# A change to a kernel

A Trainium2 kernel in raw Bass. Each change is traced through the code before it is run; then its result is given, and at the end why.

## The inputs

From the reference program:

~~~python
D_MODEL = 1024
BATCH = 1
SEQ = 256
DEPTH = 2
N_EVEN = (DEPTH + 1) // 2
N_ODD = DEPTH // 2
D_PLE = 256
D_FF = 2816
EPS = 1e-6
N_NORMS = 5
NEG_BIG = -1e30
F_MIN = 1e-6
LB_MAX = 0.999
A_HEADS = 8
A_HEAD_DIM = 64
A_WIDTH = A_HEADS * A_HEAD_DIM
A_CHUNK = 128
B_HEADS = 4
B_KEY_DIM = 128
B_VAL_DIM = 128
B_KW = B_HEADS * B_KEY_DIM
B_VW = B_HEADS * B_VAL_DIM
B_CHUNK = 64
EVEN_IN = 2 * A_WIDTH + 2 * B_KW + 2 * B_VW
EVEN_OUT = A_WIDTH + B_VW
C_HEADS = 8
C_NOPE = 128
C_ROPE = 64
C_V = 128
C_QK = C_NOPE + C_ROPE
Q_LORA = 384
KV_LORA = 256
ODD_IN = Q_LORA + KV_LORA + C_ROPE
ATTN_BLOCK = 128
ROPE_THETA = 10000.0
ATTN_SCALE = C_QK ** -0.5
DEPTH_2 = 1
ATTN_HEADS = 6
ATTN_HEAD_DIM = 64
ATTN_WIDTH = ATTN_HEADS * ATTN_HEAD_DIM
MOBA_BLOCK = 256
MOBA_TOPK = 3
MOBA_QUERY_CHUNK = 64
SSD_HEADS = 6
SSD_HEAD_DIM = 64
SSD_WIDTH = SSD_HEADS * SSD_HEAD_DIM
SSD_GROUPS = 2
SSD_STATE = 128
SSD_CONV = 4
SSD_CHUNK = 128
XBC_WIDTH = SSD_WIDTH + 2 * SSD_GROUPS * SSD_STATE
def setup_inputs(seed=0):
    out = dict(first_inputs(seed))
    for name, value in second_inputs(seed + 1).items():
        if name != "x":
            out[name + "_2"] = value
    return out
def setup_inputs(seed=0):
    import zlib
    import numpy as np
    out = dict(_drawn_inputs(seed))
    spreads = {}
    factors = {'gmlp_v_norm': 8.0,
     'gmlp_b_s': 8.0,
     'hgrn_out_norm': 8.0,
     'mla_q_a_norm': 8.0,
     'mla_kv_a_norm': 8.0,
     'mla_q_norm': 8.0,
     'mla_k_norm': 8.0,
     'conv_b_2': 7.12,
     'd_skip_2': 23.657,
     'ssd_norm_2': 15.111,
     'norm_ffn_2': 2.918,
     'norm_mix_2': 3.086,
     'dt_bias_2': 2.812,
     'a_log_2': 3.428,
     'pool_scale_2': 8.0}
    for name, (base, spread) in spreads.items():
        noise = np.random.default_rng([zlib.crc32(name.encode()), seed]).standard_normal(out[name].shape)
        drawn = base * np.exp(spread * noise) if base else spread * noise
        out[name] = __import__('jax').numpy.asarray(drawn.astype(out[name].dtype))
    for name, factor in factors.items():
        out[name] = (out[name] * factor).astype(out[name].dtype)
    return out
~~~

## The kernel

This version passes the check below. Parts that the changes do not touch are left out, as marked.

~~~python
import math
from contextlib import ExitStack
import concourse.bass as bass
from concourse import mybir
class Steps:
    def __init__(self, sem, names, calls=1):
        self.sem, self.names, self.calls, self.said = sem, names, calls, 0
    def after(self, name, call=0):
        return call * len(self.names) + self.names.index(name) + 1
    def done(self, instruction, name, call=0):
        self.said += 1
        assert self.said == self.after(name, call), (name, self.names[(self.said - 1) % len(self.names)])
        instruction.then_inc(self.sem, 1)
def build_block(nc, io, out):
    f32, f32r, i32 = mybir.dt.float32, mybir.dt.float32r, mybir.dt.int32
    ALU, ACT, AX = mybir.AluOpType, mybir.ActivationFunctionType, mybir.AxisListType
    P = 128
    T, D = io["x"].shape[1:]
    TT = T // P
    KT = D // P
# ... lines 21 to 28 left out
    PLAN = ["ffn", "even", "ffn", "ple", "ffn", "mla", "ffn", "ple", "hybrid", "ffn"]
# ... lines 30 to 48 left out
    with ExitStack() as stack:
# ... lines 50 to 58 left out
        hth = sb("hth", [P, KT, T], f32r)
        htl = sb("htl", [P, KT, T], f32r)
# ... lines 61 to 94 left out
        def bank(b, w=512):
            return ps[:, b, 0:w]
# ... lines 97 to 102 left out
        weights_used = sem("weights_used")
# ... lines 104 to 110 left out
        x_ready = sem("x_ready")
        half_ready = sem("half_ready")
# ... lines 113 to 117 left out
        cols_high = sem("cols_high")
# ... lines 119 to 159 left out
        def split_high(act, n):
            if n < 2:
                act.wait_ge(first_loaded[n], 32)
                nc.scalar.activation(first_part(wh, n, 0), first_part(raw, n, 0), ACT.Copy).then_inc(first_high, 1)
                act.wait_ge(raw_loaded[n], 32)
                nc.scalar.activation(first_part(wh, n, 1), first_part(raw, n, 1), ACT.Copy).then_inc(high_ready, 1)
# ... lines 166 to 194 left out
        def product(o, xh, xl, a, b, first, last):
            nc.tensor.matmul(o, xh, b, start=first, stop=False)
            nc.tensor.matmul(o, xh, a, start=False, stop=False)
            return nc.tensor.matmul(o, xl, a, start=False, stop=last)
        def by_rows(outs, k, n, kk, w, first, last, off=0, cols_n=None):
            c = cols_n or w
            a, b = wh[:, n % RING, kk * w + off:kk * w + off + c], wl[:, n % RING, kk * w + off:kk * w + off + c]
            for tt in range(TT):
                m = product(outs[tt], hth[:, k, tt * P:(tt + 1) * P], htl[:, k, tt * P:(tt + 1) * P], a, b, first, last)
            return m
        def by_columns(o, k, n, kk, w, off, first, last):
            c = kk * w + off
            a, b = wh[:, n % RING, c:c + P], wl[:, n % RING, c:c + P]
            nc.tensor.matmul(o, b, hth[:, k, :], start=first, stop=False)
            nc.tensor.matmul(o, a, hth[:, k, :], start=False, stop=False)
            return nc.tensor.matmul(o, a, htl[:, k, :], start=False, stop=last)
        def project_out(pe, s, c, n, by_halves=True, rest=None, order=(0, 1, 2, 3)):
            for j in range(4):
# ... lines 213 to 217 left out
                for i, (kk, half, tt) in enumerate(pieces):
                    k, at = 2 * order[j] + kk, kk * D + half * 512
                    m = product(bank(4 + 2 * tt + half), hth[:, k, tt * P:(tt + 1) * P], htl[:, k, tt * P:(tt + 1) * P],
                                wh[:, (n + j) % RING, at:at + 512], wl[:, (n + j) % RING, at:at + 512], j + kk == 0, j + kk == 4)
                    if j == 3 and i == 3:
                        m.then_inc(half_ready if by_halves else tile_ready, 1)
# ... lines 224 to 264 left out
        def turn_x(pe, s, b, to):
            if s == 0:
                pe.wait_ge(x_loaded, 16 * TT)
            else:
                pe.wait_ge(x_ready, 4 * (s - 1) + (3 + b // 2 if PLAN[s - 1] == "ple" else 2 * (b // 2 + 1)))
            turn_bank(b, KT, x, to)
        def turn_act(act, s, c, n_k, gain=None, banks=(0, 1, 2, 3), dst=None, part=None, order=(0, 1, 2, 3)):
            dst = hth if dst is None else dst
            for i in range(*(part or (0, (n_k + 1) // 2))):
                b = order[i]
                act.wait_ge(turned, bank_base[s][c] + i + 1)
                for k in range(2 * b, min(2 * b + 2, n_k)):
                    o = (k % 2) * T
                    g = 1.0 if gain is None else cols[:, gain + k:gain + k + 1]
                    m = nc.scalar.activation(dst[:, k, :], ps[:, banks[b], o:o + T], ACT.Copy, scale=g)
                m.then_inc(cols_high, 1)
        def turn_dve(dve, s, c, n_k, gain=None, banks=(0, 1, 2, 3), dst=None, dst_h=None, part=None, order=(0, 1, 2, 3)):
            dst = htl if dst is None else dst
            dst_h = hth if dst_h is None else dst_h
            for i in range(*(part or (0, (n_k + 1) // 2))):
                b = order[i]
                dve.wait_ge(cols_high, bank_base[s][c] + i + 1)
                for k in range(2 * b, min(2 * b + 2, n_k)):
                    o = (k % 2) * T
                    g = 1.0 if gain is None else cols[:, gain + k:gain + k + 1]
                    m = nc.vector.scalar_tensor_tensor(out=dst[:, k, :], in0=ps[:, banks[b], o:o + T], scalar=g,
                                                       in1=dst_h[:, k, :].bitcast(f32), op0=ALU.mult, op1=ALU.subtract)
                m.then_inc(cols_low, 1)
        def turn_tile(pe, s, tt, u):
            pe.wait_ge(x_ready, 4 * (s - 1) + 2 * tt + u + 1)
# ... lines 295 to 297 left out
        def tile_act(act, s, tt, u, gain):
            act.wait_ge(turned, bank_base[s][0] + 2 * tt + u + 1)
            for k in range(4 * u, 4 * u + 4):
                m = nc.scalar.activation(hth[:, k, tt * P:(tt + 1) * P], ps[:, 4 + 2 * tt + u, (k % 4) * P:(k % 4 + 1) * P], ACT.Copy,
                                         scale=cols[:, gain + k:gain + k + 1])
            m.then_inc(cols_high, 1)
        def tile_dve(dve, s, tt, u, gain):
            dve.wait_ge(cols_high, bank_base[s][0] + 2 * tt + u + 1)
            for k in range(4 * u, 4 * u + 4):
                m = nc.vector.scalar_tensor_tensor(out=htl[:, k, tt * P:(tt + 1) * P], in0=ps[:, 4 + 2 * tt + u, (k % 4) * P:(k % 4 + 1) * P],
                                                   scalar=cols[:, gain + k:gain + k + 1], in1=hth[:, k, tt * P:(tt + 1) * P].bitcast(f32),
# ... lines 309 to 312 left out
        def norm_act(act, s, gain, banks=(0, 1, 2, 3)):
            if s == 0:
                turn_act(act, s, 0, KT, gain, banks, part=(0, 1))
                act_ahead.through(act, 0)
                turn_act(act, s, 0, KT, gain, banks, part=(1, 3))
                act_ahead.through(act, 1)
                turn_act(act, s, 0, KT, gain, banks, part=(3, 4))
            elif gain is not None:
                turn_act(act, s, 0, KT, gain, banks, part=(0, 2))
                act_ahead.through(act, base[s] + 1)
                turn_act(act, s, 0, KT, gain, banks, part=(2, 4))
            if s == 0:
                act.wait_ge(x_loaded, 16 * TT)
            else:
                act.wait_ge(x_ready, 4 * s)
# ... lines 328 to 330 left out
        def norm_tiles_act(act, s, gain):
            for u in range(2):
                tile_act(act, s, 1, u, gain)
            nc.scalar.activation(xn[:, 1, :], x[:, 1, :], ACT.Square, scale=1 / math.sqrt(D),
                                 accum_out=mean_sq[:, 1:2]).then_inc(sq_ready, 1)
        def norm_pool(pool, s):
            for tt in range(TT):
                pool.wait_ge(sq_ready, TT * s + tt + 1)
# ... lines 339 to 344 stand in the diff
                dve_ahead.through(dve, 0)
                turn_dve(dve, s, 0, KT, gain, banks, part=(1, 3))
# ... lines 347 to 353 stand in the diff
            eng.wait_ge(rstd_ready, TT * (s + 1))
        def rms_diagonals(dve, s, r):
            rms(dve, s)
# ... lines 357 to 368 left out
        def add_result(dve, s, scale):
            following = base[s] + SLOTS_OF[PLAN[s]]
            dve_ahead.through(dve, following)
            for half in range(2):
                if half == 0:
                    dve.wait_ge(half_ready, len([p for p in PLAN[:s] if p != "ple"]) + 1)
                else:
                    dve.wait_ge(weights_used, base[s] + SLOTS_OF[PLAN[s]])
                for tt in range(TT):
# ... lines 378 to 383 stand in the diff
            d = w_down.rearrange("(k p) n -> p k n", p=P)
            def gate_up(slot, half, c0):
                v = raw_view(slot, 4, 2 * HC)
# ... lines 387 to 391 left out
            for j in range(2):
                if n == 0:
                    for i, (part, loaded) in enumerate(((slice(0, 2), first_loaded[j]), (slice(2, 4), raw_loaded[j]))):
                        for dst, src in gate_up(j, j, 0):
                            sp.dma_start(dst[:, part, :], src[:, part, :]).then_inc(loaded, 16)
# ... lines 397 to 409 left out
        def ffn_pe(pe, n, s, f):
            def gate_up(place, k, b=0):
                m = by_rows([bank(b), bank(b + 1)], k, place, k % 4, 2 * HC, k == 0, k == KT - 1)
                if k % 4 == 3:
                    m.then_inc(weights_used, 1)
            def down(place, first, last, halfway=None):
# ... lines 416 to 419 left out
                for i, (kk, tt, half) in enumerate(pieces):
                    at = kk * D + half * 512
                    m = product(bank(4 + 2 * tt + half), h[:, tt, kk * P:(kk + 1) * P], l[:, tt, kk * P:(kk + 1) * P],
# ... lines 423 to 426 left out
                    elif last and i == 3:
                        m.then_inc(half_ready, 1)
# ... lines 429 to 431 left out
            def turn_product(b=2):
                for tt in range(TT):
                    for kk in range(2):
                        at = tt * HC + kk * P
# ... lines 436 to 443 stand in the diff
                for b in range(4):
                    if s == 0 and b % 2 == 0:
                        for _ in range(8 if b == 0 else 0):
# ... lines 447 to 453 left out
                    if b == 0 and s > 0:
                        turn_x(pe, s, 2, FFN_BANKS[2])
                        turn_x(pe, s, 3, FFN_BANKS[3])
            def first_by_tiles(pe):
                turn_tile(pe, s, 0, 0)
                turn_tile(pe, s, 0, 1)
                for tt in range(TT):
                    for u in range(2):
# ... lines 462 to 464 left out
                        for kk in range(4):
                            k, at = 4 * u + kk, kk * 2 * HC
                            m = product(bank(tt), hth[:, k, tt * P:(tt + 1) * P], htl[:, k, tt * P:(tt + 1) * P],
                                        wh[:, r, at:at + 2 * HC], wl[:, r, at:at + 2 * HC], k == 0, k == KT - 1)
# ... lines 469 to 516 left out
        def ffn_act(act, n, s, f):
# ... lines 518 to 528 left out
            def high(c):
                act.wait_ge(blocks_moved, c * 16 + f * (NCH - 2) * 16)
                nc.scalar.activation(prod_tiles(prod_h), moved_tiles, ACT.Copy).then_inc(prod_high, 1)
            def high_turned(i, b, to):
                act.wait_ge(prod_turned, 2 * f + i)
                nc.scalar.activation(to[:, :, :], bank(b).rearrange("p (t k) -> p t k", t=TT), ACT.Copy)\
                  .then_inc(prod_high, 1)
            def split(c, j):
# ... lines 537 to 539 left out
                nc.scalar.activation(wh[:, r, :], raw[:, r, :], ACT.Copy).then_inc(high_ready, 1)
            if after_ple(s):
                norm_tiles_act(act, s, FFN_GAIN[f])
            else:
                norm_act(act, s, FFN_GAIN[f], FFN_BANKS)
# ... lines 545 to 571 left out
            if s + 1 in ple_of:
                turn_act(act, s + 1, 0, 2, dst=p_high, banks=(3,))
            act_ahead.before(act, n + FFN_SLOTS - 1)
        def ffn_dve(dve, n, s, f):
# ... lines 576 to 585 left out
            def low(c):
                dve.wait_ge(prod_high, c + (f * NCH + 1))
                nc.vector.tensor_tensor(prod_tiles(prod_l), moved_tiles, prod_tiles(prod_h).bitcast(f32),
                                        ALU.subtract).then_inc(prod_low, 1)
# ... lines 590 to 598 left out
            if after_ple(s):
                for u in range(2):
                    tile_dve(dve, s, 1, u, FFN_GAIN[f])
            else:
                norm_dve(dve, s, FFN_GAIN[f], FFN_BANKS)
# ... lines 604 to 629 left out
        FFN_BANKS = (2, 3, 4, 6)
# ... lines 631 to 633 left out
        FFN_GAIN = [GAINS, GAINS + 2 * KT, GAINS + 5 * KT, GAINS + 7 * KT, FFN2]
        fs = {s: PLAN[:s].count("ffn") for s in range(len(PLAN))}
# ... lines 636 to 705 left out
        def ple_act(act, s, l):
# ... lines 707 to 719 left out
            def squares(tt):
                act.wait_ge(ple_vector.sem, ple_vector.after(f"product{tt}", l))
# ... lines 722 to 742 left out
        def ple_dve(dve, s, l):
# ... lines 744 to 750 left out
            def gain(tt):
                dve.wait_ge(ple_vector.sem, ple_vector.after(f"product{tt}", l))
                ple_vector.done(nc.vector.tensor_tensor(gained[:, tt, :], xn[:, tt, :], gain_row[:, :], ALU.mult), f"gained{tt}", l)
            def add(tt):
                dve.wait_ge(ple_rstd.sem, ple_rstd.after(f"rstd{tt}", l))
                dve.wait_ge(ple_vector.sem, ple_vector.after(f"gained{tt}", l))
                for half in range(2):
                    o = slice(half * 512, (half + 1) * 512)
                    nc.vector.scalar_tensor_tensor(out=x[:, tt, o], in0=gained[:, tt, o], scalar=ple_rs[:, tt:tt + 1],
                                                   in1=x[:, tt, o], op0=ALU.mult, op1=ALU.add).then_inc(x_ready, 1)
# ... lines 761 to 842 left out
        def even_pe(pe, s):
# ... lines 844 to 855 left out
            for b in range(4):
                turn_x(pe, s, b, b)
# ... lines 858 to 903 left out
            def under_g(k):
# ... lines 905 to 913 left out
                if k == 5:
# ... lines 915 to 917 left out
                    turn_bank(0, KT, xn, TURN_BANKS[0])
                    turn_bank(1, KT, xn, TURN_BANKS[1])
# ... lines 920 to 938 left out
            def out_piece(k, tt, half):
                r, at = (n + 12 + k // 2) % RING, (k % 2) * D + half * 512
                return product(bank(4 + 2 * tt + half), hth[:, k, tt * P:(tt + 1) * P], htl[:, k, tt * P:(tt + 1) * P],
                               wh[:, r, at:at + 512], wl[:, r, at:at + 512], k == 0, k == KT - 1)
# ... lines 943 to 946 left out
            out_piece(0, 0, 0)
            turned_by(pe, s, 1, 2)
            out_piece(0, 0, 1)
            output(1)
            pe.wait_ge(EV_ACT.sem, EV_ACT.after("g"))
            for tt, k in ((1, 0), (0, 1), (1, 1)):
                for half in range(2):
                    m = out_piece(k, tt, half)
            m.then_inc(weights_used, 1)
            for j in range(1, 4):
                take_slot(pe, n + 12 + j)
                turned_by(pe, s, 1, j + 1)
                pieces = [(kk, half, tt) for kk in range(2) for half in range(2) for tt in range(TT)]
# ... lines 960 to 965 stand in the diff
                        turn_bank(2, KT, xn, TURN_BANKS[2])
                        turn_bank(3, KT, xn, TURN_BANKS[3])
                    if j == 3 and i == 3:
                        m.then_inc(half_ready, 1)
                m.then_inc(weights_used, 1)
        def even_act(act, s):
            n = base[s]
            act.wait_ge(x_ready, 4 * (s - 1))
            act.dma_start(e_w, io["gmlp_w_s"][0].rearrange("h t s -> t h s")).then_inc(w_loaded, 16)
            norm_act(act, s, GAINS + KT)
# ... lines 976 to 996 left out
            EV_ACT.done(scaled_rows(e_v, 4, ACT.Copy), "v")
# ... lines 998 to 1001 left out
            EV_ACT.done(nc.scalar.activation(e_wt, ps[:, 2:4, :], ACT.Copy), "w_cols")
            act_ahead.through(act, n + 10)
            act.wait_ge(EV_PE.sem, EV_PE.after("keys_turned"))
            EV_ACT.done(nc.scalar.activation(e_keys, ps[:, 1:3, :], ACT.Copy), "keys")
# ... lines 1006 to 1009 left out
            turn_act(act, s, 1, KT, part=(0, 2), banks=TURN_BANKS)
# ... lines 1011 to 1013 left out
            for tt in range(TT):
                act.wait_ge(EV_PE.sem, EV_PE.after(f"o{tt}"))
                EV_ACT.done(nc.scalar.activation(e_o[:, tt, :], bank(2 + tt), ACT.Copy), f"o_copied{tt}")
# ... lines 1017 to 1020 left out
            turn_act(act, s, 1, KT, part=(2, 4), banks=TURN_BANKS)
# ... lines 1022 to 1042 left out
        def even_dve(dve, s):
            n = base[s]
            norm_dve(dve, s, GAINS + KT)
# ... lines 1046 to 1159 left out
        MH, NOPE, ROPE, QL, KVL = 8, 128, 64, 384, 256
# ... lines 1161 to 1165 left out
        m_qr = ar(TT * MH * ROPE, "p (t h d) -> p t h d", t=TT, h=MH)
        m_k = ar(TT * MH * NOPE, "p (t h d) -> p t h d", t=TT, h=MH)
        m_krot = ar(TT * MH * ROPE, "p (t h d) -> p t h d", t=TT, h=MH)
        m_v = ar(TT * MH * NOPE, "p (t h d) -> p t h d", t=TT, h=MH)
        m_qt = ar(MH * T, "p (h t) -> p h t", h=MH)
        m_kt = ar(MH * T, "p (h t) -> p h t", h=MH)
        m_qrt = ar(MH // 2 * T, "p (h t) -> p h t", h=MH // 2)
        m_krt = ar(MH // 2 * T, "p (h t) -> p h t", h=MH // 2)
# ... lines 1174 to 1180 left out
        m_ss = ar(2 * TT * MH, "p (a t h) -> p a t h", a=2, t=TT)
        m_rs = ar(2 * TT * MH, "p (a t h) -> p a t h", a=2, t=TT)
# ... lines 1183 to 1191 left out
        m_ksq = xn[:, :, :].rearrange("p t (h d) -> p t h d", h=MH)
        ML_PE = Steps(sem("mla_pe"), ["k_turned0", "k_rope_turned0", "q_turned0", "scores0", "scores1", "q_turned1", "k_turned1",
# ... lines 1194 to 1196 left out
                      + [v for h in range(3, MH) for v in [f"turned{h}", f"rows_turned{h - 1}"] + [f"scores{h + 2}"] * (h + 2 < MH)
                         + [f"output{h}"]] + [f"rows_turned{MH - 1}"])
        ML_ACT = Steps(sem("mla_act"), ["sin", "c0", "c_sq_q", "c1", "c_sq_kv", "q0", "q_sq0", "k0", "k_sq0", "v0", "v1", "q1", "k_sq1",
                                        "q_sq1", "k_cols0", "q_cols0", "q2", "q_sq2", "q_cols1", "probs0", "q3", "probs1", "columns0",
                                        "k_cols1", "q_cols2", "q_cols3", "columns1", "row_high0", "probs2", "q_sq3"]
                       + [v for h in range(2, MH) for v in [f"columns{h}", f"row_high{h - 1}"] + [f"probs{h + 1}"] * (h + 1 < MH)]
                       + [f"row_high{MH - 1}"])
        ML_DVE = Steps(sem("mla_dve"), ["angles", "k_rotated", "q_rope0", "q_squares0", "k_squares0", "k_scaled0", "k_rope0", "k1",
# ... lines 1205 to 1208 left out
                       + [v for h in range(3, MH) for v in [f"row_low{h - 1}"] + [f"max{h + 2}"] * (h + 2 < MH) + [f"rows{h}"]]
                       + [f"row_low{MH - 1}"])
# ... lines 1211 to 1230 left out
        def mla_pe(pe, s):
# ... lines 1232 to 1236 left out
            for b in range(4):
                turn_x(pe, s, b, b)
            rows_product(pe, n, [bank(4), bank(5)], first_of=s)
            take_slot(pe, n + 2)
            for k in range(KT):
                m = by_rows([bank(6, 192), bank(7, 192)], k, n + 2, k, 192, k == 0, k == KT - 1)
# ... lines 1243 to 1270 left out
            def turn_k(g, banks, rope_bank):
                after_dve(f"k_scaled{g}")
                for h in range(4 * g, 4 * g + 4):
                    for tt in range(TT):
                        at = (h % 2) * T + tt * P
                        m = nc.tensor.transpose(ps[:, banks[h % 4 // 2], at:at + P], m_k[:, tt, h, :], ident[:, :])
# ... lines 1277 to 1322 left out
                m = nc.tensor.matmul(ps[:, 1, P:2 * P], m_probs_t[:, 2 * P:3 * P], m_v[:, 1, h, :], start=False, stop=True)
                ML_PE.done(m, f"output{h}")
            def turn_rows(h):
                after_dve(f"rows{h}")
# ... lines 1327 to 1345 stand in the diff
            after_act("q1")
            q_product(2, n + 7)
            after_act("q_cols0")
            after_dve("q_rope_cols0")
# ... lines 1350 to 1368 left out
            for h in range(2, MH):
# ... lines 1370 to 1373 left out
                else:
                    turn_rows(h - 1)
                    if h + 2 < MH:
                        scores(h + 2)
                out_product(h - 2, 0)
# ... lines 1379 to 1387 stand in the diff
                act.wait_ge(ML_PE.sem, ML_PE.after(name))
            norm_act(act, s, GAINS + (5 + 1) * KT)
            rms(act, s)
# ... lines 1391 to 1394 left out
            ML_ACT.done(scaled_rows(m_c[:, :, 0:512], 4, ACT.Copy), "c0")
            turn_act(act, s, 1, 5, QA, banks=(0, 1, 6), part=(0, 2))
# ... lines 1397 to 1405 left out
            scaled_rows(m_c[:, :, 512:640], 6, ACT.Copy, 128)
            for tt in range(TT):
                m = nc.scalar.activation(m_kr[:, tt, :], ps[:, 6 + tt, 128:192], ACT.Copy, scale=rstd[:, tt:tt + 1])
# ... lines 1409 to 1412 left out
            turn_act(act, s, 1, 5, QA, banks=(0, 1, 6), part=(2, 3))
            def q_rows(c):
                act.wait_ge(weights_used, n + 4 if c == 0 else n + 6 + c)
                for tt in range(TT):
                    m = nc.scalar.activation(m_q[:, tt, 2 * c:2 * c + 2, :], ps[:, Q_BANKS[c] + tt, 0:384].rearrange("p (h d) -> p h d", h=2),
                                             ACT.Copy, scale=m_crs[:, tt:tt + 1])
# ... lines 1419 to 1433 left out
            for tt in range(TT):
                m = nc.scalar.activation(m_k[:, tt, 0:4, :], kv(0)[:, tt, :, 0:NOPE], ACT.Copy, scale=m_crs[:, TT + tt:TT + tt + 1])
# ... lines 1436 to 1438 left out
            for tt in range(TT):
                m = nc.scalar.activation(m_v[:, tt, 0:4, :], kv(0)[:, tt, :, NOPE:2 * NOPE], ACT.Copy, scale=m_crs[:, TT + tt:TT + tt + 1])
# ... lines 1441 to 1443 left out
            for dst, part in ((m_k, slice(0, NOPE)), (m_v, slice(NOPE, 2 * NOPE))):
                m = nc.scalar.activation(dst[:, 0, 4:8, :], kv(4)[:, 0, :, part], ACT.Copy, scale=m_crs[:, TT:TT + 1])
# ... lines 1446 to 1452 left out
            def k_cols(g, b0, b1):
                after_pe(f"k_turned{g}")
                for j, b in enumerate((b0, b1)):
                    m = nc.scalar.activation(m_kt[:, 4 * g + 2 * j:4 * g + 2 * j + 2, :].rearrange("p h t -> p (h t)"), bank(b), ACT.Copy,
                                             scale=cols[:, KN:KN + 1])
                ML_ACT.done(m, f"k_cols{g}")
            def q_cols(c, b):
                after_pe(f"q_turned{min(c, 2)}")
                ML_ACT.done(nc.scalar.activation(m_qt[:, 2 * c:2 * c + 2, :].rearrange("p h t -> p (h t)"), bank(b), ACT.Copy,
# ... lines 1462 to 1468 left out
            def columns(h):
# ... lines 1470 to 1472 left out
                ML_ACT.done(nc.scalar.activation(m_probs_t, bank(0, 3 * P), ACT.Copy), f"columns{h}")
            def row_high(h):
                after_pe(f"rows_turned{h}")
                ML_ACT.done(nc.scalar.activation(hth[:, h, :], ps[:, 1, T:2 * T], ACT.Copy), f"row_high{h}")
# ... lines 1477 to 1494 left out
            for h in range(2, MH):
                columns(h)
                row_high(h - 1)
                if h + 1 < MH:
# ... lines 1499 to 1502 left out
            row_high(MH - 1)
# ... lines 1504 to 1526 left out
        def mla_dve(dve, s):
# ... lines 1528 to 1532 left out
            norm_dve(dve, s, GAINS + (5 + 1) * KT)
# ... lines 1534 to 1543 left out
            rest, part = 2 * math.pi, 6.28125
            for _ in range(3):
                dve_link(dve, nc.vector.scalar_tensor_tensor(out=m_ang, in0=m_n, scalar=-part, in1=m_ang, op0=ALU.mult, op1=ALU.add))
                rest -= part
                part = math.ldexp(round(math.ldexp(rest, 20)), -20) if _ == 0 else rest
# ... lines 1549 to 1664 left out
            for h in range(3, MH):
                row_low(h - 1)
                if h + 2 < MH:
# ... lines 1668 to 1672 left out
            row_low(MH - 1)
# ... lines 1674 to 1719 left out
        HA_ACT = Steps(sem("hyb_attn_act"), ["probs0", "columns0", "probs1", "columns1", "probs2", "columns2", "row_high0", "probs3",
                                             "columns3", "probs4", "columns4", "row_high1", "probs5", "columns5", "ssd_high",
                                             "rest_high"])
        HA_DVE = Steps(sem("hyb_attn_dve"), ["max0", "max1", "max2", "rows0", "max3", "rows1", "y_squares", "max4", "row_low0", "rows2",
                                             "max5", "rows3", "row_low1", "rows4", "y_rows", "rows5", "ssd_low", "rest_low"])
# ... lines 1725 to 1735 left out
        def hybrid_pe(pe, s):
            n = base[s]
            for b in range(4):
                turn_x(pe, s, b, b)
# ... lines 1740 to 1792 left out
            def turn_qk(ks, banks, name):
                for i, k in enumerate(ks):
                    for tt in range(TT):
                        at = (i % 2) * T + tt * P
                        m = nc.tensor.transpose(ps[:, banks[i // 2], at:at + P], h_u[:, tt, k * P:(k + 1) * P], ident[:, :])
# ... lines 1798 to 1820 left out
            turn_qk((4, 5), (2,), "k_turned")
            pe.wait_ge(HY_DVE.sem, HY_DVE.after("pool_low"))
            for g in range(SG):
                c = slice(g * SR * SD, (g + 1) * SR * SD)
# ... lines 1825 to 1833 stand in the diff
            def attn_scores(h):
                for qt in range(TT):
                    c0, w = qt * P, (qt + 1) * P
                    m = nc.tensor.matmul(ps[:, h % 2, c0:c0 + w], hyb_q(h, 0)[:, qt * P:(qt + 1) * P], hyb_q(h, 1)[:, 0:w],
                                         start=True, stop=True)
                HA_PE.done(m, f"scores{h}")
            def attn_turn(h):
                pe.wait_ge(HA_ACT.sem, HA_ACT.after(f"probs{h}"))
# ... lines 1842 to 1844 left out
            def attn_output(h):
                pe.wait_ge(HA_ACT.sem, HA_ACT.after(f"columns{h}"))
                if h in (2, 4):
                    pe.wait_ge(HA_DVE.sem, HA_DVE.after(f"row_low{h // 2 - 1}"))
                elif h > 0:
                    pe.wait_ge(HA_DVE.sem, HA_DVE.after(f"rows{h - 1}"))
# ... lines 1851 to 1857 left out
            def attn_rows(j):
                pe.wait_ge(HA_DVE.sem, HA_DVE.after(f"rows{2 * j + 1}"))
# ... lines 1860 to 1864 left out
            out_piece(6, 0)
# ... lines 1866 to 1869 left out
            out_piece(6, 1)
            attn_turn(0)
            attn_scores(2)
            out_piece(7, 0)
# ... lines 1874 to 1880 left out
            out_piece(7, 1).then_inc(weights_used, 1)
# ... lines 1882 to 1885 left out
            out_piece(0, 0)
# ... lines 1887 to 1889 left out
            out_piece(0, 1)
            attn_output(4)
            attn_turn(5)
            out_piece(1, 0)
            attn_output(5)
            pe.wait_ge(HA_DVE.sem, HA_DVE.after("y_rows"))
            HA_PE.done(turn_rows((4, 5), 0), "ssd_turned")
            out_piece(1, 1).then_inc(weights_used, 1)
            pe.wait_ge(HA_DVE.sem, HA_DVE.after("rows5"))
            HA_PE.done(turn_rows((2, 3), 1), "rest_turned")
            pe.wait_ge(HA_DVE.sem, HA_DVE.after("ssd_low"))
            take_slot(pe, n + 14)
            for k in (4, 5):
                for half in range(2):
                    m = out_piece(k, half)
# ... lines 1905 to 1916 stand in the diff
            HY_ACT.done(nc.scalar.activation(h_ea, a_log[:, :], ACT.Exp), "ea")
            rms(act, s)
            act_ahead.before(act, n + 5)
            act.wait_ge(weights_used, n + 6)
            for tt in range(TT):
                m = nc.scalar.activation(h_prow[:, tt, :], ps[:, 4 + tt, SH:SH + HC], ACT.Copy, scale=rstd[:, tt:tt + 1])
# ... lines 1923 to 1930 left out
            HY_ACT.done(scaled_rows(h_u[:, :, 1024:1536], 0, ACT.Copy), "u2")
# ... lines 1932 to 1934 left out
            nc.scalar.activation(h_xs, ps[:, 2:4, 0:3 * P], ACT.Copy)
            HY_ACT.done(nc.scalar.activation(h_b, ps[:, 2:4, 3 * P:4 * P], ACT.Copy), "xs_rows")
# ... lines 1937 to 1940 left out
            HY_ACT.done(scaled_rows(h_u[:, :, 0:512], 4, ACT.Copy), "u0")
# ... lines 1942 to 1947 left out
            HY_ACT.done(nc.scalar.activation(h_qkt[:, 0:4, :], ps[:, 0:2, :], ACT.Copy), "qk_cols")
            act.wait_ge(weights_used, n + 12)
            HY_ACT.done(scaled_rows(h_u[:, :, 512:1024], 6, ACT.Copy), "u1")
            act.wait_ge(HY_PE.sem, HY_PE.after("pool_turned"))
            HY_ACT.done(nc.scalar.activation(hth[:, 6:8, :].rearrange("p k t -> p (k t)"), bank(3), ACT.Copy), "pool_high")
            act.wait_ge(HY_PE.sem, HY_PE.after("k_turned"))
            HY_ACT.done(nc.scalar.activation(h_qkt[:, 4:6, :].rearrange("p k t -> p (k t)"), bank(2), ACT.Copy), "k_cols")
            act_ahead.through(act, n + 14)
            def probs(h):
                act.wait_ge(HA_DVE.sem, HA_DVE.after(f"max{h}"))
# ... lines 1958 to 1960 left out
                HA_ACT.done(m, f"probs{h}")
            def columns(h):
                act.wait_ge(HA_PE.sem, HA_PE.after(f"turned{h}"))
                HA_ACT.done(nc.scalar.activation(h_probs_t[h % 2], bank(2, 3 * P), ACT.Copy), f"columns{h}")
            def row_high(j):
                act.wait_ge(HA_PE.sem, HA_PE.after(f"rows_turned{j}"))
                HA_ACT.done(nc.scalar.activation(hth[:, j, :], ps[:, 3, T:2 * T], ACT.Copy), f"row_high{j}")
            probs(0)
            for h in range(GH):
                columns(h)
                if h in (2, 4):
                    row_high(h // 2 - 1)
                if h + 1 < GH:
                    probs(h + 1)
                if h == 3:
                    act_ahead.through(act, n + 15)
            act.wait_ge(HA_PE.sem, HA_PE.after("ssd_turned"))
            HA_ACT.done(nc.scalar.activation(hth[:, 4:6, :].rearrange("p k t -> p (k t)"), bank(0), ACT.Copy), "ssd_high")
            act.wait_ge(HA_PE.sem, HA_PE.after("rest_turned"))
            HA_ACT.done(nc.scalar.activation(hth[:, 2:4, :].rearrange("p k t -> p (k t)"), bank(1), ACT.Copy), "rest_high")
            act_ahead.before(act, n + 15)
        def hybrid_pool(pool, s):
            pool_link(pool, nc.gpsimd.memset(h_pw, 0.0))
            for b in range(2):
                pool.dma_start(h_pw[64 * b:64 * b + 64, :, 64 * b:64 * b + 64],
                               io["pool_w_2"][0].rearrange("(a b) c d -> b c a d", b=2)[b]).then_inc(pw_loaded, 16)
# ... lines 1987 to 2004 left out
            pool.wait_ge(HA_DVE.sem, HA_DVE.after("y_squares"))
            pool_link(pool, nc.gpsimd.tensor_scalar(h_yss, h_yss, 1.0 / (SR * SD), EPS, ALU.mult, ALU.add))
            HY_POOL.done(nc.gpsimd.tensor_tensor(h_yrs, h_yss, minus_half[:, 0:4], ALU.pow), "y_rstd")
        def hybrid_dve(dve, s):
# ... lines 2009 to 2107 left out
            def low(k, n_k, src):
                return nc.vector.tensor_tensor(htl[:, k:k + n_k, :].rearrange("p k t -> p (k t)"), src,
                                               hth[:, k:k + n_k, :].bitcast(f32).rearrange("p k t -> p (k t)"), ALU.subtract)
            dve.wait_ge(HY_ACT.sem, HY_ACT.after("pool_high"))
            HY_DVE.done(low(6, 2, bank(3)), "pool_low")
# ... lines 2113 to 2119 left out
            def maxima(h):
# ... lines 2121 to 2129 left out
                HA_DVE.done(nc.vector.tensor_reduce(sm[:, 1:2], pr[:, P:3 * P], AX.X, ALU.max, negate=True), f"max{h}")
            def rows(h):
# ... lines 2132 to 2137 left out
                HA_DVE.done(m, f"rows{h}")
            def row_low(j):
                dve.wait_ge(HA_ACT.sem, HA_ACT.after(f"row_high{j}"))
                HA_DVE.done(low(j, 1, ps[:, 3, T:2 * T]), f"row_low{j}")
# ... lines 2142 to 2152 left out
            HA_DVE.done(nc.vector.tensor_reduce(h_yss, h_ysq.rearrange("p t n -> p (t n)").rearrange("p (n d) -> p n d", d=SR * SD),
# ... lines 2154 to 2164 left out
            HA_DVE.done(nc.vector.tensor_tensor(xn[:, :, 384:768].rearrange("p t (g d) -> p t g d", g=SG),
                                                h_y.rearrange("p t (g d) -> p t g d", g=SG),
                                                repeated(h_yrs.rearrange("p (t g) -> p t g", t=TT), 3, SR * SD), ALU.mult), "y_rows")
            rows(5)
            dve_ahead.through(dve, n + 15)
            dve.wait_ge(HA_ACT.sem, HA_ACT.after("ssd_high"))
            HA_DVE.done(low(4, 2, bank(0)), "ssd_low")
            dve.wait_ge(HA_ACT.sem, HA_ACT.after("rest_high"))
            HA_DVE.done(low(2, 2, bank(1)), "rest_low")
            add_result(dve, s, 1.0)
        def skip(y, xs):
            for tt in range(TT):
                m = nc.vector.tensor_tensor(y[:, tt * SH:(tt + 1) * SH, :], xs[:, tt * SH:(tt + 1) * SH, :],
                                            repeated(d_skip[:, :], 2, SD), ALU.mult)
            return m
# ... lines 2180 to 2203 left out
        def final_dve(dve):
# ... lines 2205 to 2216 left out
            dve.wait_ge(gain_loaded, 16 * (PLAN.count("ple") + 1))
# ... lines 2218 to 2237 left out
        def _(sp):
            for tt in range(TT):
                sp.dma_start(x[:, tt, :], io["x"][0, tt * P:(tt + 1) * P, :]).then_inc(x_loaded, 16)
            for s, name in enumerate(PLAN):
                n, f = base[s], fs[s]
# ... lines 2243 to 2248 left out
                if name == "ple":
                    ple_load(sp, s, ples[s])
                if name == "ffn":
# ... lines 2252 to 2262 left out
        def _(pool):
# ... lines 2264 to 2271 left out
            for s, name in enumerate(PLAN):
# ... lines 2273 to 2281 left out
                if name == "ple":
# ... lines 2283 to 2285 left out
        def _(act):
            load_rows(act, PARAM_ROWS)
            act.wait_ge(cols_turned, 1)
            nc.scalar.activation(cols[:, :], ps[:, 3, 0:ROWS_A], ACT.Copy).then_inc(cols_ready, 1)
            nc.scalar.activation(conv_cols[:, :], ps[:, 3, P:P + ROWS_B], ACT.Copy).then_inc(cols_ready, 1)
# ... lines 2291 to 2293 left out
            for s, name in enumerate(PLAN):
# ... lines 2295 to 2298 left out
                if name == "hybrid":
                    hybrid_act(act, s)
                if name == "ple":
# ... lines 2302 to 2308 stand in the diff
            final_act(act)
        @block.vector
        def _(dve):
            dve.wait_ge(cols_ready, 2)
# ... lines 2313 to 2320 left out
            for s, name in enumerate(PLAN):
# ... lines 2322 to 2329 left out
                if name == "ple":
                    ple_dve(dve, s, ples[s])
                if name == "ffn":
                    ffn_dve(dve, base[s], s, fs[s])
            final_dve(dve)
        @block.tensor
        def _(pe):
# ... lines 2337 to 2343 left out
            for s, name in enumerate(PLAN):
# ... lines 2345 to 2350 left out
                if name == "ple":
                    ple_pe(pe, s, ples[s])
                if name == "ffn":
                    ffn_pe(pe, base[s], s, fs[s])
# ... lines 2355 to 2373 left out
~~~

## The check

Each version is built for the chip and then run in the instruction-level simulator with its race detector on. The run must end, and the outputs must be finite and agree with the reference within bounds. A version can fail by a data race, a semaphore race, a deadlock, NaN or inf, wrong values, a read of memory that it has not written, or a refusal by the build. The simulator fills memory that was never written with NaN and refuses most reads of bytes that still belong to an earlier tile.

## Change 1, to the kernel above

~~~diff
--- before.py
+++ after.py
@@ -339,6 +339,12 @@
                 pool_link(pool, nc.gpsimd.tensor_scalar(mean_sq[:, tt:tt + 1], mean_sq[:, tt:tt + 1], EPS, None, ALU.add))
                 nc.gpsimd.tensor_tensor(rstd[:, tt:tt + 1], mean_sq[:, tt:tt + 1], minus_half[:, 0:1], ALU.pow)\
                   .then_inc(rstd_ready, 1)
+        def turned_ahead(s):
+            return 0 < s < len(PLAN) and PLAN[s] == "ffn" and PLAN[s - 1] != "ple"
+        def turn_ahead(pe, s):
+            if turned_ahead(s):
+                for b in range(2):
+                    turn_x(pe, s, b, FFN_BANKS[b])
         def norm_dve(dve, s, gain, banks=(0, 1, 2, 3)):
             if s == 0:
                 turn_dve(dve, s, 0, KT, gain, banks, part=(0, 1))
@@ -347,7 +353,8 @@
                 dve_ahead.through(dve, 1)
                 turn_dve(dve, s, 0, KT, gain, banks, part=(3, 4))
             else:
-                turn_dve(dve, s, 0, KT, gain, banks, part=(0, 2))
+                if not turned_ahead(s):
+                    turn_dve(dve, s, 0, KT, gain, banks, part=(0, 2))
                 dve_ahead.through(dve, base[s] + 1)
                 turn_dve(dve, s, 0, KT, gain, banks, part=(2, 4))
         def rms(eng, s):
@@ -378,6 +385,8 @@
                     a = x[:, tt, half * 512:(half + 1) * 512]
                     nc.vector.scalar_tensor_tensor(out=a, in0=bank(4 + 2 * tt + half), scalar=scale, in1=a,
                                                    op0=ALU.mult, op1=ALU.add).then_inc(x_ready, 1)
+                if half == 0 and turned_ahead(s + 1):
+                    turn_dve(dve, s + 1, 0, KT, FFN_GAIN[fs[s + 1]], FFN_BANKS, part=(0, 2))
         def ffn_load(sp, n, w_gate, w_up, w_down):
             g = w_gate.rearrange("(k p) n -> p k n", p=P)
             u = w_up.rearrange("(k p) n -> p k n", p=P)
@@ -436,8 +445,9 @@
                         m = nc.tensor.transpose(ps[:, b, at:at + P], prod[:, tt, kk * P:(kk + 1) * P], ident[:, :])
                 m.then_inc(prod_turned, 1)
             def first_by_features(pe):
-                turn_x(pe, s, 0, FFN_BANKS[0])
-                turn_x(pe, s, 1, FFN_BANKS[1])
+                if not turned_ahead(s):
+                    turn_x(pe, s, 0, FFN_BANKS[0])
+                    turn_x(pe, s, 1, FFN_BANKS[1])
                 if s == 0:
                     turn_x(pe, s, 2, FFN_BANKS[2])
                     turn_x(pe, s, 3, FFN_BANKS[3])
@@ -960,6 +970,8 @@
                 if j == 3:
                     pieces.sort(key=lambda v: v[1])
                 for i, (kk, half, tt) in enumerate(pieces):
+                    if j == 3 and i == 7:
+                        turn_ahead(pe, s + 1)
                     m = out_piece(2 * j + kk, tt, half)
                     if j == 1 and i == 3:
                         pe.wait_ge(rows_ready, TT * (call_base[s][1] + 1))
@@ -1327,19 +1339,19 @@
                 for tt in range(TT):
                     m = nc.tensor.transpose(ps[:, 1, T + tt * P:T + (tt + 1) * P], xn[:, tt, h * P:(h + 1) * P], ident[:, :])
                 ML_PE.done(m, f"rows_turned{h}")
-            def out_product(h, half):
+            def out_product(h, half, tts=range(TT)):
                 place = n + 9 + h // 2
                 if half == 0:
                     after_dve(f"row_low{h}")
                     if h % 2 == 0:
                         take_slot(pe, place)
                 at = (h % 2) * D + half * 512
-                for tt in range(TT):
+                for tt in tts:
                     m = product(bank(4 + 2 * tt + half), hth[:, h, tt * P:(tt + 1) * P], htl[:, h, tt * P:(tt + 1) * P],
                                 wh[:, place % RING, at:at + 512], wl[:, place % RING, at:at + 512], h == 0, h == MH - 1)
                 if h == MH - 1 and half == 0:
                     m.then_inc(half_ready, 1)
-                if h % 2 == 1 and half == 1:
+                if h % 2 == 1 and half == 1 and tts[-1] == TT - 1:
                     m.then_inc(weights_used, 1)
             turn_k(0, (2, 3), 4)
             turn_q(0, (5,), 6)
@@ -1379,9 +1391,13 @@
                 output(h)
                 out_product(h - 2, 1)
             turn_rows(MH - 1)
-            for h in (MH - 2, MH - 1):
-                out_product(h, 0)
-                out_product(h, 1)
+            out_product(MH - 2, 0)
+            out_product(MH - 2, 1, (0,))
+            out_product(MH - 1, 0)
+            out_product(MH - 2, 1, (1,))
+            out_product(MH - 1, 1, (0,))
+            turn_ahead(pe, s + 1)
+            out_product(MH - 1, 1, (1,))
         def mla_act(act, s):
             n = base[s]
             def after_pe(name):
@@ -1825,9 +1841,9 @@
                 m = nc.tensor.matmul(ps[:, 3, c], h_c[:, 5 + g, P:T], h_state[:, c], start=True, stop=True)
             HY_PE.done(m, "y")
             OUT_PLACE = {k: n + 12 + OUT_ORDER.index(k // 2) for k in range(KT)}
-            def out_piece(k, half):
+            def out_piece(k, half, tts=range(TT)):
                 at, r = (k % 2) * D + half * 512, OUT_PLACE[k] % RING
-                for tt in range(TT):
+                for tt in tts:
                     m = product(bank(4 + 2 * tt + half), hth[:, k, tt * P:(tt + 1) * P], htl[:, k, tt * P:(tt + 1) * P],
                                 wh[:, r, at:at + 512], wl[:, r, at:at + 512], k == 6, k == 3)
                 return m
@@ -1905,12 +1921,12 @@
             m.then_inc(weights_used, 1)
             pe.wait_ge(HA_DVE.sem, HA_DVE.after("rest_low"))
             take_slot(pe, n + 15)
-            for half in range(2):
-                for k in (2, 3):
-                    m = out_piece(k, half)
-                if half == 0:
-                    m.then_inc(half_ready, 1)
-            m.then_inc(weights_used, 1)
+            out_piece(2, 0)
+            out_piece(3, 0).then_inc(half_ready, 1)
+            out_piece(2, 1)
+            out_piece(3, 1, (0,))
+            turn_ahead(pe, s + 1)
+            out_piece(3, 1, (1,)).then_inc(weights_used, 1)
         def hybrid_act(act, s):
             n = base[s]
             norm_act(act, s, MIX2)
@@ -2302,7 +2318,7 @@
                     ple_act(act, s, ples[s])
                 if name == "ffn":
                     if s == len(PLAN) - 1:
-                        act.wait_ge(x_ready, 4 * s)
+                        act.wait_ge(x_ready, 4 * (s - 1) + 2)
                         act.dma_start(gain_row[:, :], io["norm_final_2"].rearrange("(o n) -> o n", o=1).partition_broadcast(P))\
                            .then_inc(gain_loaded, 16)
                     ffn_act(act, base[s], s, fs[s])
~~~

### Trace

1. The hunks, in order.
- Lines 339 on: new `turned_ahead(s)` and `turn_ahead(pe, s)`; PE transposes x into `FFN_BANKS[0:2]`, which are banks 2 and 3, and raises `turned`.
- `norm_dve`: skips `part=(0, 2)` of `turn_dve` for such a stage.
- `add_result`: after half 0, DVE runs that part for stage s+1, writing `htl[:, 0:4]`, waiting on `cols_high`, raising `cols_low`.
- `first_by_features`: skips the two turns already made.
- `even_pe`: `turn_ahead` before piece 7 of j = 3.
- `out_product` in `mla_pe`: takes `tts`; `weights_used` rises only when the last tt is 1.
- The tail of `mla_pe`: reordered, with `turn_ahead` before the last piece.
- `out_piece` in `hybrid_pe`: takes `tts`.
- The tail of `hybrid_pe`: `turn_ahead` before `out_piece(3, 1, (1,))`.
- ACT block: the `gain_row` wait falls from `4 * s` to `4 * (s - 1) + 2`.

2. Where does it apply? PLAN is ffn, even, ffn, ple, ffn, mla, ffn, ple, hybrid, ffn. An ffn at s > 0 whose predecessor is not ple: s = 2 (after even), s = 6 (after mla), s = 9 (after hybrid). s = 4 follows ple. `turned_ahead(10)` is False by the length test. `FFN_GAIN` and `fs` are defined before the blocks run.

3. The x wait. For s+1 = 9, `turn_x` with b = 0, 1 waits `x_ready` at 4*8 + 2 = 34. `add_result` raises it twice in half 0, after the 32 of earlier stages. Banks 0 and 1 of the turn cover k = 0..3, columns 0..511 of x, exactly half 0. The read is ordered.

4. Can PE wait for ever? DVE half 0 needs `half_ready`, raised before `turn_ahead` in all three tails: even at i == 3, mla at `out_product(7, 0)`, hybrid at `out_piece(3, 0)`. DVE also runs `dve_ahead.through(dve, following)` first. Slot `following` of the ring reuses a place that, with RING at least 2, was released no later than the last slot but one; `weights_used` for that one precedes the tail. RING itself is left out, and so are the bodies behind `through`. Nothing printed closes a cycle there.

5. Can DVE wait for ever? After half 0 it waits `cols_high`, which ACT raises in `norm_act(s + 1)`, after `turned`. At s = 9 ACT would first meet the `gain_row` wait. Had it stayed 36, DVE would never reach half 1. It is now 34, which half 0 supplies. The ring work, then `part=(2, 4)`, comes after. Half 1 waits for all `weights_used` of stage s, which PE gives without further help. The cycle is closed off. The gain row was last read in the ple stage 7, whose DVE work ends before `x_ready` reaches 32, so the earlier DMA is ordered after that read.

6. Counts. `turned`, `cols_high` and `cols_low` each keep one increment per bank in the same order b = 0, 1, 2, 3; only the place in the program moves. In mla, `range(TT)[-1]` is 1, so ordinary calls still raise `weights_used`. The tail raises it once, at `out_product(7, 1, (1,))`; the (6, ...) calls have even h. `half_ready` rises once. The count agrees.

7. PSUM accumulation. Outputs go to banks 4..7. For mla, bank 5 gets h = 6 then 7, and bank 7 gets h = 6 then 7. In hybrid, bank 5 gets k = 2 then 3, and bank 7 gets k = 2 then 3, tt = 1 last. The transposes write banks 2 and 3, so no group's written-bits are cleared, as those clear per 2 KiB bank.

8. Are banks 2 and 3 free? In hybrid, ACT reads `bank(2, 3 * P)` in `columns5` and `ps[:, 3, T:2 * T]` in `row_high1`; both precede ACT's `rest_high`, and the DVE reads precede `rest_low`, which PE awaits. In mla, the last rows and low parts precede `row_low7`, awaited in `out_product(7, 0)`; the score banks are left out. In even, j = 3 waits `turned_by(pe, s, 1, 4)`; `TURN_BANKS` is left out.

9. What does the last piece still read while ACT and DVE write the new columns? Once the turns signal, ACT in `turn_act(... part=(0, 2))` writes `hth[:, 0..3, :]`, and DVE in `turn_dve` writes `htl[:, 0..3, :]`.
- Even: pieces sorted by half are (0,0,0), (0,0,1), (1,0,0), (1,0,1), (0,1,0), (0,1,1), (1,1,0), (1,1,1). Piece 7 has kk = 1, k = 2*3 + 1 = 7. It reads `hth[:, 7]`, disjoint from 0..3. Closed.
- Mla: the last piece is h = 7, reading `hth[:, 7]`. Disjoint. Closed. All earlier k pieces are ahead of the transposes on PE, and the Trainium skill's TensorE page says matmuls complete in program order, so `turned` covers them.

10. Hybrid: the order of k is 6, 7, 0, 1, 4, 5, 2, 3, and the flag `k == 3` marks the stop. The last piece is `out_piece(3, 1, (1,))`, issued after `turn_ahead(pe, s + 1)`. It runs `product(bank(7), hth[:, 3, 128:256], htl[:, 3, 128:256], ...)`: two matmuls loading `hth[:, 3]`, one loading `htl[:, 3]`.

11. Who orders ACT against it? At s = 9, ACT passes `x_ready` >= 34, then `norm_act` goes to `turn_act` with i = 0: waits `turned`, writes `hth[:, 0]` and `hth[:, 1]`. With i = 1 it waits `turned` at `bank_base[9][0] + 2`, raised by the second transpose bank, which PE issues before the last piece. It then writes `hth[:, 2, :]` and `hth[:, 3, :]`. The signal covers PE work up to the transposes, not the following matmuls. No wait on `weights_used` at base[8] + 16 stands before it in the printed path: `act_ahead.through(act, base[s] + 1)` comes after part (0, 2); lines 518 to 528 of `ffn_act` are left out, but a wait there for PE's last increment is not visible.

12. DVE has the same hole. `turn_dve` in `add_result` waits `cols_high` only, then writes `htl[:, 3, :]`, while the third matmul of that piece reads `htl[:, 3, 128:256]`. DVE's wait `weights_used >= base[s] + SLOTS_OF[...]` stands in half 1, after this write. This one has no intervening wait in the printed lines.

13. Weighing. The even and mla tails leave k = 7 for last, and their accesses close on the transposes' in-order signal. The hybrid tail leaves k = 3, inside the range overwritten. The first fault met is the ACT write of `hth[:, 3]`, followed by the DVE write of `htl[:, 3]`, each unordered with PE's reads. Wrong values could follow, but the race detector would report the unordered pair first. The forecast is a data race.

Verdict before the run: it fails with a data race (chance of passing: 4 in 100).

### Result

The version failed with a data race.

~~~text
RaceCondition: Single-core race (core 0)
WRITE(hth) without proper synchronization with prior op READ(hth) which is PE instruction #5417, but this WRITE is only synchronized with PE instructions through #5415.
Prior Instruction I-7066 :  PE Matmult out=[dt.float32@ps_set+3584:[[4096, 128], [1, 512]]] in=[dt.float32r@wh_set+1536:[[6144, 128], [1, 512]], dt.float32r@hth_set+896:[[2048, 128], [1, 128]]] start_tensor_calc=False stop_tensor_calc=False tile_size=(128, 128) tile_position=(0, 0) 
Current Instruction I-1815 : ACT Activation out=[dt.float32r@hth_set+768:[[2048, 128], [1, 256]]] in=[dt.float32@ps_set+1792:[[4096, 128], [1, 256]], 0, dt.float32@cols_set+91:[[115, 128], [1, 1]], 0] func=ActivationFunctionType.Copy  update:S[cols_high]++1
~~~

## Trying a fix

Step 11 found this. PE #5417 is the second matmul of `out_piece(3, 1, (1,))`, reading `hth_set+896`. ACT's write starts at 768, which is `hth[:, 3, :]`, and is ordered only through #5415, the last bank 3 transpose. That turn must follow the piece; bank 2's may precede it.

~~~diff
--- before.py
+++ after.py
@@ -342,7 +342,7 @@
         def turned_ahead(s):
             return 0 < s < len(PLAN) and PLAN[s] == "ffn" and PLAN[s - 1] != "ple"
-        def turn_ahead(pe, s):
+        def turn_ahead(pe, s, turns=range(2)):
             if turned_ahead(s):
-                for b in range(2):
+                for b in turns:
                     turn_x(pe, s, b, FFN_BANKS[b])
         def norm_dve(dve, s, gain, banks=(0, 1, 2, 3)):
@@ -1926,6 +1926,7 @@
             out_piece(2, 1)
             out_piece(3, 1, (0,))
-            turn_ahead(pe, s + 1)
+            turn_ahead(pe, s + 1, (0,))
             out_piece(3, 1, (1,)).then_inc(weights_used, 1)
+            turn_ahead(pe, s + 1, (1,))
         def hybrid_act(act, s):
             n = base[s]
~~~

The first turn releases only columns k = 0 and 1, already fully read. The second now follows the k = 3 reads, so `turned` orders ACT, and `cols_high` orders DVE, behind them. Both turns keep their order and count, and `weights_used` still rises without needing half 1. The even and mla tails end on k = 7. A fault in stage 9 that the race hid, or one resting on left-out lines, is the remaining risk. Chance of passing: 88 in 100.

The patched version passed the check.

The run confirms that moving bank 3's turn behind the k = 3 piece orders both writers of column 3; it was not run on a chip. It cures the fault and gives up only that turn's place ahead of the piece, while bank 2's stays ahead. "must follow the piece" is too strong: ACT and DVE waits on the piece's `weights_used` could order the writes too. The even and mla tails show no such slip.

## Why change 1 failed

A semaphore raised by one PE matmul or transpose covers the work up to that instruction and none that PE issues later. The rule comes from the code and the message. Before change 1 the turns followed every output matmul on PE, so `turned` covered those reads. The Trainium skill's architecture page, "The Big Picture", calls unsynced concurrent access a real hazard, so a chip is exposed too; whether its timing would corrupt values was not run.

The trace in hindsight. Steps 10 to 12 decided it, and they hold: the message names exactly the ACT write that step 11 forecast.

Step 4 assumed "RING at least 2" and left the `through` bodies open. Step 8 left mla's score banks and `TURN_BANKS` open. Step 11 leaned on left-out lines of `ffn_act`; the message settles that no wait there orders the pair. The pass of the patched version supports the open points of steps 4 and 8, in the simulator only.

The second race, DVE writing `htl[:, 3, :]` in step 12, was not reported. The patched version lacks it too, since `cols_high` for columns 2 and 3 now follows a turn that PE issues after the piece.

To carry over. When the next stage's transposes are moved ahead of the last output matmuls, list the `hth` and `htl` columns those matmuls still read and check them against the columns that the transposes' semaphore lets ACT and DVE overwrite, separately for each transposed bank and for each tail's order of k.
